# A change to a kernel

A Trainium2 kernel in Tile. Each change is traced through the code before it is run; then its result is given, and at the end why.

## The inputs

From the reference program:

~~~python
D_MODEL = 1024
BATCH = 1
SEQ = 512
DEPTH = 2
N_META = 16
S5_GROUP = 16
S5_GROUPS = D_MODEL // S5_GROUP
S5_STATE = 64
N_HEADS = 16
HEAD_DIM = D_MODEL // N_HEADS
D_FF = ((8 * D_MODEL + 3 * 256 - 1) // (3 * 256)) * 256
Q_BLOCK = 128
N_A_LAYERS = DEPTH // 2
N_B_LAYERS = DEPTH - N_A_LAYERS
RMS_EPS = 1e-6
DT_MIN = 1e-3
DT_MAX = 1e-1
kernel_name = "s5_yoco_stickbreaking_hybrid"
_drawn_inputs = setup_inputs
def setup_inputs(seed: int = 0) -> dict:
    key = jax.random.key(seed)
    ks = jax.random.split(key, 24)
    f32 = jnp.float32
    G, P, C = S5_GROUPS, S5_STATE, S5_GROUP
    HD = N_HEADS * HEAD_DIM
    x = jax.random.normal(ks[0], (BATCH, SEQ, D_MODEL), f32)
    meta_tokens = jax.random.normal(ks[1], (N_META, D_MODEL), f32)
    norm_mix = 1.0 + 0.02 * jax.random.normal(ks[2], (DEPTH, D_MODEL), f32)
    norm_ffn = 1.0 + 0.02 * jax.random.normal(ks[3], (DEPTH, D_MODEL), f32)
    n_idx = jnp.arange(P, dtype=f32)
    s5_a_re = -0.5 + 0.01 * jax.random.normal(ks[4], (N_A_LAYERS, G, P), f32)
    s5_a_im = math.pi * n_idx + 0.01 * jax.random.normal(ks[5], (N_A_LAYERS, G, P), f32)
    s5_log_dt = jax.random.uniform(ks[6], (N_A_LAYERS, G), f32, math.log(DT_MIN), math.log(DT_MAX))
    s5_b_re = jax.random.normal(ks[7], (N_A_LAYERS, G, P, C), f32) * (2 * C) ** -0.5
    s5_b_im = jax.random.normal(ks[8], (N_A_LAYERS, G, P, C), f32) * (2 * C) ** -0.5
    s5_c_re = jax.random.normal(ks[9], (N_A_LAYERS, G, C, P), f32) * P ** -0.5
    s5_c_im = jax.random.normal(ks[10], (N_A_LAYERS, G, C, P), f32) * P ** -0.5
    s5_d = jax.random.normal(ks[11], (N_A_LAYERS, D_MODEL), f32)
    s5_w_glu = jax.random.normal(ks[12], (N_A_LAYERS, D_MODEL, 2 * D_MODEL), f32) * D_MODEL ** -0.5
    norm_kv = 1.0 + 0.02 * jax.random.normal(ks[13], (D_MODEL,), f32)
    w_kv = jax.random.normal(ks[14], (D_MODEL, 2 * HD), f32) * D_MODEL ** -0.5
    w_q = jax.random.normal(ks[15], (N_B_LAYERS, D_MODEL, HD), f32) * D_MODEL ** -0.5
    w_o = jax.random.normal(ks[16], (N_B_LAYERS, HD, D_MODEL), f32) * HD ** -0.5
    w_ffn_in = jax.random.normal(ks[17], (DEPTH, D_MODEL, 2 * D_FF), f32) * D_MODEL ** -0.5
    w_ffn_out = jax.random.normal(ks[18], (DEPTH, D_FF, D_MODEL), f32) * D_FF ** -0.5
    norm_final = 1.0 + 0.02 * jax.random.normal(ks[19], (D_MODEL,), f32)
    return {"x": x, "meta_tokens": meta_tokens, "norm_mix": norm_mix, "norm_ffn": norm_ffn,
            "s5_a_re": s5_a_re, "s5_a_im": s5_a_im, "s5_log_dt": s5_log_dt,
            "s5_b_re": s5_b_re, "s5_b_im": s5_b_im, "s5_c_re": s5_c_re, "s5_c_im": s5_c_im,
            "s5_d": s5_d, "s5_w_glu": s5_w_glu, "norm_kv": norm_kv, "w_kv": w_kv,
            "w_q": w_q, "w_o": w_o, "w_ffn_in": w_ffn_in, "w_ffn_out": w_ffn_out,
            "norm_final": norm_final}
def setup_inputs(seed=0):
    import zlib
    import numpy as np
    out = dict(_drawn_inputs(seed))
    spreads = {}
    factors = {'norm_mix': 5.137,
     'norm_ffn': 2.989,
     's5_a_re': 8.0,
     'norm_kv': 4.878,
     'norm_final': 2.846}
    for name, (base, spread) in spreads.items():
        noise = np.random.default_rng([zlib.crc32(name.encode()), seed]).standard_normal(out[name].shape)
        drawn = base * np.exp(spread * noise) if base else spread * noise
        out[name] = __import__('jax').numpy.asarray(drawn.astype(out[name].dtype))
    for name, factor in factors.items():
        out[name] = (out[name] * factor).astype(out[name].dtype)
    return out
~~~

## The kernel

This version passes the check below. Parts that the changes do not touch are left out, as marked.

~~~python
import math
from contextlib import ExitStack
import numpy as np
import concourse.bass as bass
import concourse.tile as tile
from concourse import mybir
from concourse._compat import with_exitstack
F32 = mybir.dt.float32
F32R = mybir.dt.float32r
BF16 = mybir.dt.bfloat16
I32 = mybir.dt.int32
ACTF = mybir.ActivationFunctionType
ALU = mybir.AluOpType
PSUM = bass.MemoryType.PSUM
DRAM = bass.MemoryType.DRAM
D = 1024
KD = D // 128
NTOK = 528
NREAL = 512
T = 8
NCH = NTOK // T
NG = 64
NPAIR = NG // 2
NST = 64
# ... lines 25 to 30 stand in the diff
EPS = 1e-6
MAGIC = 12582912.0
# ... lines 33 to 39 stand in the diff
    base = ctx.enter_context(tc.tile_pool(name="base", bufs=1))
    raw_p = ctx.enter_context(tc.tile_pool(name="wraw", bufs=3))
    wh_p = ctx.enter_context(tc.tile_pool(name="wh", bufs=3))
    wl_p = ctx.enter_context(tc.tile_pool(name="wl", bufs=3))
    rs_p = ctx.enter_context(tc.tile_pool(name="rs", bufs=1))
    x_p = ctx.enter_context(tc.tile_pool(name="xs", bufs=1))
    dram = ctx.enter_context(tc.tile_pool(name="dram", bufs=2, space=DRAM))
    h = [base.tile([128, NTOK], F32, tag=f"h{k}", name=f"h{k}") for k in range(KD)]
    gv = base.tile([128, 7, KD], F32, tag="gv", name="gv")
    ident = base.tile([128, 128], F32, tag="ident", name="ident")
    ones = base.tile([128, 128], F32, tag="ones", name="ones")
    epsc = base.tile([128, 1], F32, tag="epsc", name="epsc")
    steps = []
    def add_w(src, n, kt):
        for f in range(n):
            k0 = 0
            while k0 < kt:
# ... lines 57 to 63 stand in the diff
        steps.append((w_kv, hp, 0, KD))
        steps.append((w_q, hp, 0, KD))
        steps.append((w_kv, KD + hp, 0, KD))
    add_w(w_o, KD, KD)
    add_w(w_in1, 2 * KF, KD)
    add_w(w_out1, KD, KF)
    raws, splits = {}, {}
    state = {"load": 0, "split": 0, "use": 0}
    def w_load(n):
        while state["load"] <= min(n, len(steps) - 1):
            i = state["load"]
            src, f, k0, nk = steps[i]
            r = raw_p.tile([128, 8, 128], F32, tag="raw", name=f"raw{i}")
            sp.dma_start(out=r[:, 0:nk, :], in_=src[f, :, k0 * 128:(k0 + nk) * 128].rearrange("p (k m) -> p k m", m=128))
            raws[i] = r
            state["load"] += 1
    def w_split(n):
        while state["split"] <= min(n, len(steps) - 1):
            i = state["split"]
            w_load(i + 2)
            src, f, k0, nk = steps[i]
            r = raws.pop(i)[:, 0:nk, :]
            wh = wh_p.tile([128, 8, 128], F32R, tag="wh", name=f"wh{i}")
            wl = wl_p.tile([128, 8, 128], F32R, tag="wl", name=f"wl{i}")
            act.activation(out=wh[:, 0:nk, :], in_=r, func=ACTF.Copy)
            dve.tensor_tensor(out=wl[:, 0:nk, :], in0=r, in1=wh[:, 0:nk, :], op=ALU.subtract)
            splits[i] = (wh, wl)
            state["split"] += 1
    def w_next():
# ... lines 93 to 95 left out
        return splits.pop(i), steps[i][3], steps[i][2]
    def mm_steps(ps, xh, xl, cols, first=True, last=True):
        (wh, wl), nk, k0 = w_next()
        for k in range(nk):
            kk = k0 + k
            for j, (w, x) in enumerate(((wh, xh), (wh, xl), (wl, xh))):
                for (pc, c0, n) in cols:
                    pe.matmul(ps[pc][:, 0:n], lhsT=w[:, k, :], rhs=x[kk][:, c0:c0 + n],
                              start=(first and k == 0 and j == 0), stop=(last and k == nk - 1 and j == 2))
            yield
    def mm_tile(ps, xh, xl, cols, first=True, last=True):
        for _ in mm_steps([ps[:, 0], ps[:, 1]], xh, xl, cols, first, last):
            pass
    COLS_A = [(0, 0, 264), (1, 264, 264)]
    def x_tiles(tag, n):
        a = [x_p.tile([128, n], F32R, tag=f"{tag}h{k}", name=f"{tag}h{k}") for k in range(KD)]
        b = [x_p.tile([128, n], F32R, tag=f"{tag}l{k}", name=f"{tag}l{k}") for k in range(KD)]
        return a, b
    def split_x(k, xh, xl, n, gain):
        if gain is None:
            act.activation(out=xh[k], in_=h[k][:, 0:n], func=ACTF.Copy)
            dve.tensor_tensor(out=xl[k], in0=h[k][:, 0:n], in1=xh[k], op=ALU.subtract)
        else:
            g = gv[:, gain, k:k + 1]
            act.activation(out=xh[k], in_=h[k][:, 0:n], func=ACTF.Copy, scale=g)
            dve.scalar_tensor_tensor(out=xl[k], in0=h[k][:, 0:n], scalar=g, in1=xh[k], op0=ALU.mult, op1=ALU.subtract)
    def ssq_add(k, ssq, n, eng=None):
        e = eng or pool
        if k == 0:
            e.tensor_tensor(out=ssq, in0=h[k][:, 0:n], in1=h[k][:, 0:n], op=ALU.mult)
        else:
            sq = rs_p.tile([128, NTOK], F32, tag="sq", name="sq")
            e.tensor_tensor(out=sq[:, 0:n], in0=h[k][:, 0:n], in1=h[k][:, 0:n], op=ALU.mult)
            e.tensor_tensor(out=ssq, in0=ssq, in1=sq[:, 0:n], op=ALU.add)
# ... lines 130 to 141 stand in the diff
        v, t = tmp
        for j in range(2):
            pe.matmul(ps[j][:, 0:m], lhsT=ones, rhs=ssq[:, j * m:(j + 1) * m], start=True, stop=True)
        for j in range(2):
            dve.tensor_scalar(out=v[:, j * m:(j + 1) * m], in0=ps[j][:, 0:m], scalar1=1.0 / D, scalar2=EPS, op0=ALU.mult, op1=ALU.add)
        rn, v, t = r[:, 0:n], v[:, 0:n], t[:, 0:n]
        act.preload_act_table_set("natural_log_exp_and_others")
        act.activation(out=t, in_=v, func=ACTF.Ln)
        act.activation(out=rn, in_=t, func=ACTF.Exp, scale=-0.5)
        dve.tensor_tensor(out=t, in0=rn, in1=rn, op=ALU.mult)
        dve.tensor_tensor(out=t, in0=t, in1=v, op=ALU.mult)
        dve.tensor_scalar(out=t, in0=t, scalar1=-0.5, scalar2=1.5, op0=ALU.mult, op1=ALU.add)
        dve.tensor_tensor(out=rn, in0=rn, in1=t, op=ALU.mult)
        return r
    sp.dma_start(out=gv, in_=gvec)
    dve.memset(ones, 1.0)
# ... lines 158 to 173 stand in the diff
        rev = s5.tile([NCH, NCH], F32, tag="rev", name="rev")
        with tc.tile_pool(name="init", bufs=1) as ini:
            def sm(tag, shape=(128, NPAIR), dt=F32):
# ... lines 177 to 196 stand in the diff
                n = sm(f"{tg}n")
                p = sm(f"{tg}p")
                dve.tensor_scalar(out=x, in0=x, scalar1=-87.0, scalar2=88.0, op0=ALU.max, op1=ALU.min)
                dve.tensor_scalar(out=t, in0=x, scalar1=1.4426950408889634, scalar2=MAGIC + 127.0, op0=ALU.mult, op1=ALU.add)
                dve.tensor_scalar(out=n, in0=t, scalar1=MAGIC + 127.0, scalar2=None, op0=ALU.subtract)
                dve.scalar_tensor_tensor(out=x, in0=n, scalar=-0.693359375, in1=x, op0=ALU.mult, op1=ALU.add)
                dve.scalar_tensor_tensor(out=x, in0=n, scalar=2.12194440e-4, in1=x, op0=ALU.mult, op1=ALU.add)
                dve.tensor_scalar(out=t.bitcast(I32), in0=t.bitcast(I32), scalar1=23, scalar2=None, op0=ALU.logical_shift_left)
                dve.tensor_scalar(out=p, in0=x, scalar1=1.0 / 5040, scalar2=None, op0=ALU.mult)
                for c in (1.0 / 720, 1.0 / 120, 1.0 / 24, 1.0 / 6, 0.5, 1.0):
                    dve.scalar_tensor_tensor(out=p, in0=p, scalar=c, in1=x, op0=ALU.add, op1=ALU.mult)
                dve.scalar_tensor_tensor(out=dst, in0=p, scalar=1.0, in1=t, op0=ALU.add, op1=ALU.mult)
            dt = sm("dt")
            ang = sm("ang")
            kq = sm("kq")
            ph = sm("ph", (128, T + 1, NPAIR), I32)
            phc = sm("phc", (128, NCH, NPAIR), I32)
            pha = sm("pha", (128, NCH, NPAIR))
            hpi = sm("hpi", (128, 1))
            mg = sm("mg", (128, T + 1, NPAIR))
            xa = sm("xa")
            pool.memset(ph[:, 0, :], 0)
            pool.memset(phc[:, 0, :], 0)
            dve.memset(hpi, math.pi / 2)
# ... lines 221 to 226 stand in the diff
                dve.scalar_tensor_tensor(out=ang, in0=kq, scalar=c, in1=ang, op0=ALU.mult, op1=ALU.add)
            dve.tensor_scalar(out=ang, in0=ang, scalar1=4294967296.0 / (2 * math.pi), scalar2=2147483520.0, op0=ALU.mult, op1=ALU.min)
            dve.tensor_scalar(out=ph[:, 1, :], in0=ang, scalar1=-2147483520.0, scalar2=None, op0=ALU.max)
            def int_powers(p, cnt):
                n = 2
                while n < cnt:
                    m = min(n, cnt - n)
                    pool.tensor_tensor(out=p[:, n, :], in0=p[:, n // 2, :], in1=p[:, n // 2, :], op=ALU.add)
                    if m > 1:
                        pool.tensor_tensor(out=p[:, n + 1:n + m, :], in0=p[:, 1:m, :],
                                           in1=p[:, n:n + 1, :].to_broadcast([128, m - 1, NPAIR]), op=ALU.add)
                    n += m
# ... lines 239 to 245 stand in the diff
                m = n // 2
# ... lines 247 to 265 stand in the diff
            fi = sm("fi")
            am1 = sm("am1")
            dve.tensor_tensor(out=den, in0=are, in1=are, op=ALU.mult)
            dve.tensor_tensor(out=t0, in0=aim, in1=aim, op=ALU.mult)
            dve.tensor_tensor(out=den, in0=den, in1=t0, op=ALU.add)
            dve.reciprocal(out=den, in_=den)
            dve.tensor_scalar(out=am1, in0=pr[:, 0, 1, :], scalar1=1.0, scalar2=None, op0=ALU.subtract)
            a_i = pr[:, 1, 1, :]
            dve.tensor_tensor(out=fr, in0=am1, in1=are, op=ALU.mult)
            dve.tensor_tensor(out=t0, in0=a_i, in1=aim, op=ALU.mult)
            dve.tensor_tensor(out=fr, in0=fr, in1=t0, op=ALU.add)
            dve.tensor_tensor(out=fr, in0=fr, in1=den, op=ALU.mult)
            dve.tensor_tensor(out=fi, in0=a_i, in1=are, op=ALU.mult)
# ... lines 279 to 346 stand in the diff
            m = mtile[o % 2]
# ... lines 348 to 385 stand in the diff
            dve.tensor_tensor(out=t1, in0=v, in1=cb, op=ALU.mult)
            dve.tensor_tensor(out=t2, in0=v, in1=sb, op=ALU.mult)
            dve.tensor_tensor(out=t1[:, 0], in0=t1[:, 0], in1=t2[:, 1], op=ALU.add)
# ... lines 389 to 417 stand in the diff
            for b in range(2):
                act.activation(out=zf.rearrange("p a s -> p s a")[:, 4 * b:4 * b + 4], in_=zp[:, b, 0:4 * NCH].rearrange("p (s a) -> p s a", s=4), func=ACTF.Gelu_apprx_tanh)
# ... lines 420 to 438 stand in the diff
        m = n // 2
        with ExitStack() as fx:
            hp_ = fx.enter_context(tc.tile_pool(name="hid", bufs=1))
            ft = fx.enter_context(tc.tile_pool(name="ft", bufs=2))
            psum = fx.enter_context(tc.tile_pool(name="psF", bufs=4, space=PSUM))
            def bank2(name):
                return psum.tile([128, 2, 512], F32, tag="b2", name=name)
# ... lines 446 to 448 left out
            for f in range(KF):
                if len(cols) == 2:
                    pg, pu = bank2("pg"), bank2("pu")
                    mm_tile(pg, xh, xl, cols)
                    mm_tile(pu, xh, xl, cols)
                    ga, ua = pg[:, :, 0:m], pu[:, :, 0:m]
                    shp = lambda t: t.rearrange("p (a b) -> p a b", a=2)
                else:
                    pgu = bank2("pgu")
# ... lines 458 to 461 left out
                if rstd is None:
                    rp = bank2("rp")
                    rstd = make_rstd([rp[:, 0], rp[:, 1]], ssq, n, [ft.tile([128, n], F32, tag=x, name=x) for x in ("g", "s")])
                rv = shp(rstd[:, 0:n])
                g_ = ft.tile([128, n], F32, tag="g", name="g")
                s_ = ft.tile([128, n], F32, tag="s", name="s")
                dve.tensor_tensor(out=shp(g_), in0=ga, in1=rv, op=ALU.mult)
                act.activation(out=s_, in_=g_, func=ACTF.Silu)
                pool.tensor_tensor(out=s_, in0=s_, in1=rstd[:, 0:n], op=ALU.mult)
                dve.tensor_tensor(out=shp(s_), in0=shp(s_), in1=ua, op=ALU.mult)
                act.activation(out=hh[f], in_=s_, func=ACTF.Copy)
                dve.tensor_tensor(out=hl[f], in0=s_, in1=hh[f], op=ALU.subtract)
            for d in range(KD):
                ps = bank2("po")
                c = cols
                mm_tile(ps, hh, hl, c, True, False)
                mm_tile(ps, hh, hl, c, False, False)
                mm_tile(ps, hh, hl, c, False, True)
                if len(cols) == 2:
                    hv = h[d][:, 0:n].rearrange("p (a b) -> p a b", a=2)
                    dve.tensor_tensor(out=hv, in0=hv, in1=ps[:, :, 0:m], op=ALU.add)
# ... lines 483 to 494 left out
    with ExitStack() as ax:
        ac = ax.enter_context(tc.tile_pool(name="ac", bufs=1))
        qk = ax.enter_context(tc.tile_pool(name="qk", bufs=2))
        pz = ax.enter_context(tc.tile_pool(name="pz", bufs=2, space=PSUM))
        pw = ax.enter_context(tc.tile_pool(name="pw", bufs=2, space=PSUM))
        pj = ax.enter_context(tc.tile_pool(name="pj", bufs=3, space=PSUM))
        pp = ax.enter_context(tc.tile_pool(name="pp", bufs=1, space=PSUM))
# ... lines 502 to 506 left out
        sp.dma_start(out=mtmp[:, 0:128], in_=c_mask)
# ... lines 508 to 511 left out
        of = [ac.tile([128, NREAL], F32, tag=f"of{k}", name=f"of{k}") for k in range(KD)]
# ... lines 513 to 517 left out
        def proj_k(hp):
            ps = [bank(pj, "pj"), bank(pj, "pj")]
            yield from mm_steps(ps, kvh, kvl, COLS_A)
            if not rb:
                rp = [bank(pz, "z"), bank(pz, "z")]
                rb.append(make_rstd(rp, ssq2, NTOK, [ac.tile([128, NTOK], F32, tag=x, name=x) for x in ("kf", "ob")]))
# ... lines 524 to 532 left out
        def proj_q(hp):
            ps = bank(pj, "pj")
# ... lines 535 to 546 left out
        def proj_v(hp):
            ps = [bank(pj, "pj"), bank(pj, "pj")]
# ... lines 549 to 556 left out
            s0 = vp0.rearrange("p (k e x) -> p k e x", k=4, e=2)
            s1 = vp1[0:16, 0:128].rearrange("p (e x) -> p e x", e=2)
# ... lines 559 to 623 left out
        def att_pv(hd):
            hp, hh_ = divmod(hd, 2)
            ps = bank(pp, "pv")
# ... lines 627 to 653 left out
        def o_steps(d):
            ps = bank(pj, "pj")
            yield from mm_steps([ps], oh, ol, [(0, 0, NREAL)])
            opend.append((d, ps))
        def all_steps():
            for hp in range(KD):
# ... lines 660 to 666 left out
                yield from proj_v(hp)
        steps_it = all_steps()
        for w in range(2 * KD + 3):
            ev = micro(w)
            for s_ in range(12):
                next(steps_it, None)
                for e in ev.get(s_, []):
                    e()
            if w == 2 * KD:
                for k in range(6):
                    osplit(k)
        for k in range(6, KD):
            osplit(k)
        for d in range(KD):
            for _ in o_steps(d):
                pass
            _, ps = opend.pop()
            dve.tensor_tensor(out=h[d][:, 0:NREAL], in0=h[d][:, 0:NREAL], in1=ps, op=ALU.add)
            ssq_add(d, ssq3, NREAL)
    x2h, x2l = x_tiles("x", NREAL)
    for d in range(KD):
# ... lines 688 to 690 left out
    with tc.tile_pool(name="fin", bufs=3) as fin, tc.tile_pool(name="psE", bufs=1, space=PSUM) as psE:
        rp = psE.tile([128, 2, 512], F32, tag="rp", name="rp")
        r = make_rstd([rp[:, 0], rp[:, 1]], ssq4, NREAL, [fin.tile([128, NREAL], F32, tag="o", name="o") for _ in range(2)])
        for d in range(KD):
            t = fin.tile([128, NREAL], F32, tag="o", name="o")
            dve.scalar_tensor_tensor(out=t, in0=h[d][:, 0:NREAL], scalar=gv[:, G_FIN, d:d + 1], in1=r[:, 0:NREAL], op0=ALU.mult, op1=ALU.mult)
            sp.dma_start(out=out[d], in_=t)
def _build(tc, *args):
    with tc.manual_schedule():
        trunk_kernel(tc, *args)
def _pack(i):
    f = np.float32
    a = {k: np.asarray(v) for k, v in i.items()}
    tok = np.concatenate([a["meta_tokens"], a["x"][0]], 0)
    c = np.ascontiguousarray
    o = {}
    o["xt"] = c(tok.reshape(NCH, T, D)[:, ::-1])
    o["xu"] = c(tok.reshape(NCH, T, NG, CH)[:, ::-1].transpose(1, 3, 2, 0).reshape(128, NG, NCH))
    o["xn"] = c(tok[::-1].T.reshape(KD, 128, NTOK).transpose(1, 0, 2))
    def gp(m):
        m = m.reshape((NPAIR, 2, NST) + m.shape[2:])
# ... lines 712 to 721 stand in the diff
    o["c_rev"] = c(np.eye(NCH, dtype=f)[::-1])
    o["c_i16"] = c(np.tile(np.eye(CH, dtype=f), (8, 1)))
    q, k = np.meshgrid(np.arange(128), np.arange(128), indexing="ij")
    o["c_mask"] = np.where(k <= q, f(-1e30), f(0)).astype(f)
    def pw(w, order=None):
        kt, n = w.shape[0] // 128, w.shape[1] // 128
        p = w.reshape(kt, 128, n, 128).transpose(2, 1, 0, 3).reshape(n, 128, kt * 128)
# ... lines 729 to 731 left out
    o["w_glu"] = pw(a["s5_w_glu"][0], inter(KD))
    o["w_in0"] = pw(a["w_ffn_in"][0], inter(KF))
    o["w_out0"] = pw(a["w_ffn_out"][0])
    o["w_kv"] = pw(a["w_kv"])
    o["w_q"] = pw(a["w_q"][0])
    o["w_o"] = pw(a["w_o"][0])
# ... lines 738 to 744 stand in the diff
    import concourse.tile as _tile
    from concourse import mybir as _mybir
    from concourse.bass_utils import run_bass_kernel_spmd as _run
    nc = _bacc.Bacc("TRN2", target_bir_lowering=False, num_devices=1)
    packed = _pack(inputs)
    arrays, args = {}, []
    for name in _ORDER:
        arrays[f"in_{name}"] = packed[name]
        args.append(nc.dram_tensor(f"in_{name}", packed[name].shape, _mybir.dt.float32, kind="ExternalInput").ap())
    args.append(nc.dram_tensor("out_0", (KD, 128, NREAL), _mybir.dt.float32, kind="ExternalOutput").ap())
# ... lines 755 to 758 left out
    return np.ascontiguousarray(got.reshape(D, NREAL)[:, ::-1].T)[None]
~~~

## The check

Each version is built for the chip and then run in the instruction-level simulator with its race detector on. The run must end, and the outputs must be finite and agree with the reference within bounds. A version can fail by a data race, a semaphore race, a deadlock, NaN or inf, wrong values, a read of memory that it has not written, or a refusal by the build. The simulator fills memory that was never written with NaN and refuses most reads of bytes that still belong to an earlier tile. Tile gives a tile its slot at its first write; tiles of one tag take their slots in the order in which the code first writes them, while other ready work may be reordered; a deadlock over slots is found when the kernel is built.

## Change 1, to the kernel above

~~~diff
--- before.py
+++ after.py
@@ -25,6 +25,8 @@
 CH = 16
 NH = 16
 AHEAD = 2
+N1F = 8
+N1K = 4
 HD = 64
 DFF = 2816
 KF = DFF // 128
@@ -33,7 +35,7 @@
 G_MIX0, G_FFN0, G_KV, G_MIX1, G_FFN1, G_FIN, G_D = range(7)
 OFF = {0: 0, 1: 128, 2: 256, 3: 384}
 @with_exitstack
-def trunk_kernel(ctx, tc, xt, xu, xn, prm, bw, cw, gu, gvec, c_id, c_rev, c_i16, c_mask,
+def trunk_kernel(ctx, tc, xt, xu, xn, prm, octp, gvec, c_id, c_rev, c_i16, c_mask,
                  w_glu, w_in0, w_out0, w_kv, w_q, w_o, w_in1, w_out1, out):
     nc = tc.nc
     pe, dve, act, pool, sp = nc.tensor, nc.vector, nc.scalar, nc.gpsimd, nc.sync
@@ -57,7 +59,10 @@
                 nk = min(8, kt - k0)
                 steps.append((src, f, k0, nk))
                 k0 += nk
-    add_w(w_glu, 2 * KD, KD)
+    for f in range(N1F):
+        steps.append((w_glu, f, 0, N1K))
+    for f in range(2 * KD):
+        steps.append((w_glu, f, N1K if f < N1F else 0, KD - N1K if f < N1F else KD))
     add_w(w_in0, 2 * KF, KD)
     add_w(w_out0, KD, KF)
     for hp in range(KD):
@@ -130,12 +135,6 @@
     def new_ssq(n):
         t = rs_p.tile([128, NTOK], F32, tag="ssq", name="ssq")
         return t[:, 0:n]
-    def newton_rsqrt(r, v, t):
-        dve.reciprocal(out=r, in_=r)
-        dve.tensor_tensor(out=t, in0=r, in1=r, op=ALU.mult)
-        dve.tensor_tensor(out=t, in0=t, in1=v, op=ALU.mult)
-        dve.tensor_scalar(out=t, in0=t, scalar1=-0.5, scalar2=1.5, op0=ALU.mult, op1=ALU.add)
-        dve.tensor_tensor(out=r, in0=r, in1=t, op=ALU.mult)
     def make_rstd(ps, ssq, n, tmp):
         m = n // 2
         r = rs_p.tile([128, NTOK], F32, tag="rstd", name="rstd")
@@ -158,16 +157,18 @@
     dve.memset(epsc, EPS)
     with ExitStack() as s5x:
         s5 = s5x.enter_context(tc.tile_pool(name="s5", bufs=1))
-        psum = s5x.enter_context(tc.tile_pool(name="psA", bufs=4, space=PSUM))
+        psum = s5x.enter_context(tc.tile_pool(name="psA", bufs=3, space=PSUM))
+        pstg = s5x.enter_context(tc.tile_pool(name="psS", bufs=2, space=PSUM))
         def bank2(name):
             return psum.tile([128, 2, 512], F32, tag="b2", name=name)
+        def bank1(name):
+            return pstg.tile([128, 512], F32, tag="b1", name=name)
         ct = s5.tile([128, NPAIR, NCH], F32, tag="ct", name="ct")
         st = s5.tile([128, NPAIR, NCH], F32, tag="st", name="st")
-        dec = s5.tile([128, NPAIR, NCH], F32, tag="dec", name="dec")
-        bt = s5.tile([128, 2, NPAIR, CH], F32, tag="bt", name="bt")
-        bblk = s5.tile([128, 2, NPAIR, 32], F32, tag="bblk", name="bblk")
-        cc = s5.tile([128, 2, NPAIR, CH], F32, tag="cc", name="cc")
         pr = s5.tile([128, 2, T + 1, NPAIR], F32, tag="pr", name="pr")
+        y1 = s5.tile([128, T + 1, NPAIR, 2], F32, tag="y1", name="y1")
+        y2 = s5.tile([128, T + 1, NPAIR, 2], F32, tag="y2", name="y2")
+        m8 = s5.tile([128, NPAIR], F32, tag="m8", name="m8")
         rsu = s5.tile([128, NCH], F32, tag="rsu", name="rsu")
         dg = s5.tile([128, KD], F32, tag="dg", name="dg")
         i16 = s5.tile([128, CH], F32, tag="i16", name="i16")
@@ -177,20 +178,12 @@
                 return ini.tile(list(shape), dt, tag=tag, name=tag)
             pm = sm("pm", (128, 3, NPAIR))
             act.dma_start(out=pm, in_=prm)
-            craw = sm("craw", (128, 2, NPAIR, CH))
-            gut = sm("gut", (128, NPAIR, CH))
             xtt = sm("xtt", (NCH, T, D))
-            for j in range(2):
-                sp.dma_start(out=xtt[:, 4 * j:4 * j + 4, :], in_=xt[:, 4 * j:4 * j + 4, :])
-            act.dma_start(out=bt, in_=bw)
-            act.dma_start(out=craw, in_=cw)
-            act.dma_start(out=gut, in_=gu)
+            for j in range(4):
+                sp.dma_start(out=xtt[:, 2 * j:2 * j + 2, :], in_=xt[:, 2 * j:2 * j + 2, :])
             act.dma_start(out=ident, in_=c_id)
             act.dma_start(out=rev, in_=c_rev)
             act.dma_start(out=i16, in_=c_i16)
-            for k in range(KD):
-                sp.dma_start(out=h[k], in_=xn[:, k, :])
-            w_load(1)
             are, aim, ldt = pm[:, 0, :], pm[:, 1, :], pm[:, 2, :]
             def exp_poly(dst, x, tg):
                 t = sm(f"{tg}t")
@@ -221,6 +214,7 @@
             dve.memset(mg[:, 0, :], 1.0)
             exp_poly(dt, ldt, "ea")
             dve.tensor_tensor(out=ang, in0=dt, in1=aim, op=ALU.mult)
+            dve.tensor_tensor(out=xa, in0=dt, in1=are, op=ALU.mult)
             dve.tensor_scalar(out=kq, in0=ang, scalar1=0.15915494309189535, scalar2=MAGIC, op0=ALU.mult, op1=ALU.add)
             dve.tensor_scalar(out=kq, in0=kq, scalar1=MAGIC, scalar2=None, op0=ALU.subtract)
             for c in (-6.28125, -0.0019350051879882812, -3.0199159819e-07):
@@ -239,7 +233,6 @@
             int_powers(ph, T + 1)
             pool.tensor_copy(phc[:, 1, :], ph[:, T, :])
             int_powers(phc, NCH)
-            dve.tensor_tensor(out=xa, in0=dt, in1=are, op=ALU.mult)
             exp_poly(mg[:, 1, :], xa, "eb")
             n = 2
             while n <= T:
@@ -247,19 +240,27 @@
                 dve.tensor_tensor(out=mg[:, m + 1:n + 1, :], in0=mg[:, 1:m + 1, :],
                                   in1=mg[:, m:m + 1, :].to_broadcast([128, m, NPAIR]), op=ALU.mult)
                 n *= 2
+            ss = sm("ss", (NCH, T))
+            sqj = sm("sqj", (NCH, D))
+            def square(j):
+                act.activation(out=sqj, in_=xtt[:, j, :], func=ACTF.Square, accum_out=ss[:, j:j + 1])
             sc = float(np.nextafter(np.float32(2 * math.pi / 4294967296.0), np.float32(0)))
             cs = sm("cs", (128, T + 1, NPAIR))
             sn = sm("sn", (128, T + 1, NPAIR))
+            for j in range(3):
+                square(j)
             act.activation(out=sn, in_=ph, func=ACTF.Sin, scale=sc)
             act.activation(out=cs, in_=ph, func=ACTF.Abs)
             act.activation(out=cs, in_=cs, func=ACTF.Sin, scale=-sc, bias=hpi)
             dve.tensor_tensor(out=pr[:, 0], in0=mg, in1=cs, op=ALU.mult)
             dve.tensor_tensor(out=pr[:, 1], in0=mg, in1=sn, op=ALU.mult)
-            act.activation(out=pha, in_=phc, func=ACTF.Abs)
-            act.activation(out=ct, in_=pha.rearrange("p c a -> p a c"), func=ACTF.Sin, scale=-sc, bias=hpi)
-            act.activation(out=st, in_=phc.rearrange("p c a -> p a c"), func=ACTF.Sin, scale=sc)
-            act.activation(out=dec, in_=mg[:, T, :].unsqueeze(2).to_broadcast([128, NPAIR, NCH]), func=ACTF.Copy)
-            pool.memset(dec[:, :, 0:1], 0.0)
+            dve.tensor_copy(m8, mg[:, T, :])
+            for j in range(3, T):
+                square(j)
+            for a0, a1 in ((0, 8), (8, NPAIR)):
+                act.activation(out=pha[:, :, a0:a1], in_=phc[:, :, a0:a1], func=ACTF.Abs)
+                act.activation(out=ct[:, a0:a1], in_=pha[:, :, a0:a1].rearrange("p c a -> p a c"), func=ACTF.Sin, scale=-sc, bias=hpi)
+                act.activation(out=st[:, a0:a1], in_=phc[:, :, a0:a1].rearrange("p c a -> p a c"), func=ACTF.Sin, scale=sc)
             den = sm("den")
             t0 = sm("t0")
             fr = sm("fr")
@@ -279,68 +280,121 @@
             dve.tensor_tensor(out=t0, in0=am1, in1=aim, op=ALU.mult)
             dve.tensor_tensor(out=fi, in0=fi, in1=t0, op=ALU.subtract)
             dve.tensor_tensor(out=fi, in0=fi, in1=den, op=ALU.mult)
-            def bc(x):
-                return x.unsqueeze(2).to_broadcast([128, NPAIR, CH])
-            tcc = sm("tcc", (128, NPAIR, CH))
-            dve.tensor_tensor(out=cc[:, 0], in0=craw[:, 0], in1=bc(fr), op=ALU.mult)
-            dve.tensor_tensor(out=tcc, in0=craw[:, 1], in1=bc(fi), op=ALU.mult)
-            dve.tensor_tensor(out=cc[:, 0], in0=cc[:, 0], in1=tcc, op=ALU.subtract)
-            dve.tensor_tensor(out=cc[:, 1], in0=craw[:, 0], in1=bc(fi), op=ALU.mult)
-            dve.tensor_tensor(out=tcc, in0=craw[:, 1], in1=bc(fr), op=ALU.mult)
-            dve.tensor_tensor(out=cc[:, 1], in0=cc[:, 1], in1=tcc, op=ALU.add)
-            dve.tensor_tensor(out=bt, in0=bt, in1=gut.unsqueeze(1).to_broadcast([128, 2, NPAIR, CH]), op=ALU.mult)
-            pool.memset(bblk, 0.0)
-            pool.tensor_copy(bblk[0:64, :, :, 0:CH], bt[0:64])
-            pool.tensor_copy(bblk[64:128, :, :, CH:2 * CH], bt[64:128])
+            def fb(x):
+                return x.unsqueeze(1).to_broadcast([128, T + 1, NPAIR])
+            qr = sm("qr", (128, T + 1, NPAIR))
+            qi = sm("qi", (128, T + 1, NPAIR))
+            qt = sm("qt", (128, T + 1, NPAIR))
+            dve.tensor_tensor(out=qr, in0=pr[:, 0], in1=fb(fr), op=ALU.mult)
+            dve.tensor_tensor(out=qt, in0=pr[:, 1], in1=fb(fi), op=ALU.mult)
+            dve.tensor_tensor(out=qr, in0=qr, in1=qt, op=ALU.subtract)
+            dve.tensor_tensor(out=qi, in0=pr[:, 0], in1=fb(fi), op=ALU.mult)
+            dve.tensor_tensor(out=qt, in0=pr[:, 1], in1=fb(fr), op=ALU.mult)
+            dve.tensor_tensor(out=qi, in0=qi, in1=qt, op=ALU.add)
+            for g2 in range(2):
+                a = slice(64 * g2, 64 * g2 + 64)
+                act.activation(out=y1[0:64, :, :, g2], in_=qr[a], func=ACTF.Copy)
+                act.activation(out=y1[64:128, :, :, g2], in_=qi[a], func=ACTF.Copy, scale=-1.0)
+                act.activation(out=y2[0:64, :, :, g2], in_=qi[a], func=ACTF.Copy, scale=-1.0)
+                act.activation(out=y2[64:128, :, :, g2], in_=qr[a], func=ACTF.Copy, scale=-1.0)
             dve.tensor_tensor(out=dg, in0=gv[:, G_D, :], in1=gv[:, G_MIX0, :], op=ALU.mult)
-            ss = sm("ss", (NCH, T))
-            sqj = sm("sqj", (NCH, D))
             vv = sm("vv", (NCH, T))
             tt = sm("tt", (NCH, T))
+            rr = sm("rr", (NCH, T))
             rx = sm("rx", (NCH, T, CH))
-            for j in range(T):
-                act.activation(out=sqj, in_=xtt[:, j, :], func=ACTF.Square, accum_out=ss[:, j:j + 1])
             dve.tensor_scalar(out=vv, in0=ss, scalar1=1.0 / D, scalar2=EPS, op0=ALU.mult, op1=ALU.add)
-            act.activation(out=ss, in_=vv, func=ACTF.Sqrt)
-            newton_rsqrt(ss, vv, tt)
-            dve.tensor_copy(rx, ss.unsqueeze(2).to_broadcast([NCH, T, CH]))
-            rps = bank2("rps")
-            pe.matmul(rps[:, 0, 0:NCH], lhsT=rx.rearrange("a b c -> a (b c)"), rhs=ident[0:NCH, 0:NCH], start=True, stop=True)
-            dve.tensor_copy(rsu, rps[:, 0, 0:NCH])
+            dve.tensor_scalar(out=tt.bitcast(I32), in0=vv.bitcast(I32), scalar1=1, scalar2=None, op0=ALU.logical_shift_right)
+            dve.tensor_scalar(out=rr.bitcast(I32), in0=tt.bitcast(I32), scalar1=-1.0, scalar2=float(0x5F3759DF), op0=ALU.mult, op1=ALU.add)
+            for _ in range(3):
+                dve.tensor_tensor(out=tt, in0=rr, in1=rr, op=ALU.mult)
+                dve.scalar_tensor_tensor(out=tt, in0=tt, scalar=-0.5, in1=vv, op0=ALU.mult, op1=ALU.mult)
+                dve.scalar_tensor_tensor(out=rr, in0=tt, scalar=1.5, in1=rr, op0=ALU.add, op1=ALU.mult)
+            dve.tensor_copy(rx, rr.unsqueeze(2).to_broadcast([NCH, T, CH]))
+            rps = bank1("rps")
+            pe.matmul(rps[:, 0:NCH], lhsT=rx.rearrange("a b c -> a (b c)"), rhs=ident[0:NCH, 0:NCH], start=True, stop=True)
+            dve.tensor_copy(rsu, rps[:, 0:NCH])
         oc = s5x.enter_context(tc.tile_pool(name="oct", bufs=1))
         oc2 = s5x.enter_context(tc.tile_pool(name="oct2", bufs=2))
+        oc3 = s5x.enter_context(tc.tile_pool(name="oct3", bufs=3))
         mtile = [oc.tile([128, 8, 128], F32, tag=f"m{i}", name=f"m{i}") for i in range(2)]
-        stile = [oc.tile([128, 2, 4, NCH + 1], F32, tag=f"s{i}", name=f"s{i}") for i in range(2)]
+        stile = [oc.tile([128, 4, 2, NCH + 1], F32, tag=f"s{i}", name=f"s{i}") for i in range(2)]
         for i in range(2):
             pool.memset(mtile[i], 0.0)
             pool.memset(stile[i][:, :, :, 0:1], 0.0)
         zh, zl = x_tiles("x", NTOK)
-        oo, et, uu = {}, {}, {}
-        def pb(o, comp, s0, s1):
-            return pr[:, comp, s0:s1, 4 * o:4 * o + 4].rearrange("p s a -> p a s").unsqueeze(3).to_broadcast([128, 4, s1 - s0, CH])
-        def vb(x, o, comp, n):
-            return x[:, comp, 4 * o:4 * o + 4, :].unsqueeze(2).to_broadcast([128, 4, n, CH])
-        def tables(o):
-            u = oc2.tile([128, 8, NCH], F32, tag="u", name="u")
+        opd, uu, ett_, oo, stg, vps, ysbs = {}, {}, {}, {}, {}, {}, {}
+        def loads(o):
+            p = oc2.tile([128, 704], F32, tag="op", name="op")
+            sp.dma_start(out=p, in_=octp[o])
+            u = oc3.tile([128, 8, NCH], F32, tag="u", name="u")
             sp.dma_start(out=u, in_=xu[:, 8 * o:8 * o + 8, :])
-            ot = oc2.tile([128, 2, 4, T + 1, CH], F32, tag="ot", name="ot")
-            tmp = oc.tile([128, 4, T + 1, CH], F32, tag="tmp", name="tmp")
+            opd[o], uu[o] = p, u
+        def pb(o, comp):
+            return pr[:, comp, 1:T, 4 * o:4 * o + 4].rearrange("p s a -> p a s").unsqueeze(3).to_broadcast([128, 4, T - 1, CH])
+        def e_stage(o):
+            p = opd[o]
+            s_ = bank1("stg")
+            stg[o] = s_
+            b_ = s_[:, 0:128].rearrange("p (e q c) -> p e q c", e=2, q=4)
+            dve.tensor_tensor(out=b_, in0=p[:, 0:128].rearrange("p (e q c) -> p e q c", e=2, q=4),
+                              in1=p[:, 128:192].rearrange("p (q c) -> p q c", q=4).unsqueeze(1).to_broadcast([128, 2, 4, CH]), op=ALU.mult)
+            act.activation(out=s_[:, 128:384], in_=p[:, 192:448], func=ACTF.Copy)
+            pool.tensor_tensor(out=uu[o], in0=uu[o], in1=rsu.unsqueeze(1).to_broadcast([128, 8, NCH]), op=ALU.mult)
+            et = oc.tile([128, 2, 4, T, CH], F32, tag="e", name="e")
+            act.activation(out=et[:, :, :, 0, :], in_=b_, func=ACTF.Copy)
+            n = T - 1
+            def vb(e):
+                return b_[:, e].unsqueeze(2).to_broadcast([128, 4, n, CH])
+            ta = oc.tile([128, 4, n, CH], F32, tag="ta", name="ta")
+            tb = oc.tile([128, 4, n, CH], F32, tag="tb", name="tb")
+            dve.tensor_tensor(out=et[:, 0, :, 1:], in0=vb(0), in1=pb(o, 0), op=ALU.mult)
+            dve.tensor_tensor(out=ta, in0=vb(1), in1=pb(o, 1), op=ALU.mult)
+            pool.tensor_tensor(out=et[:, 0, :, 1:], in0=et[:, 0, :, 1:], in1=ta, op=ALU.subtract)
+            dve.tensor_tensor(out=et[:, 1, :, 1:], in0=vb(0), in1=pb(o, 1), op=ALU.mult)
+            dve.tensor_tensor(out=tb, in0=vb(1), in1=pb(o, 0), op=ALU.mult)
+            pool.tensor_tensor(out=et[:, 1, :, 1:], in0=et[:, 1, :, 1:], in1=tb, op=ALU.add)
+            return et
+        def e_trans(o, et):
+            ep = bank2("ep")
+            for e in range(2):
+                for q in range(4):
+                    pe.transpose(ep[:, e, 128 * q:128 * q + 128], et[:, e, q].rearrange("p s c -> p (s c)"), ident)
+            ett = oc.tile([128, 2, 4, 128], F32, tag="et", name="et")
+            for e in range(2):
+                act.activation(out=ett[:, e], in_=ep[:, e].rearrange("p (q m) -> p q m", q=4), func=ACTF.Copy)
+            ett_[o] = ett
+        def v_mm(o):
+            ett, u = ett_.pop(o), uu[o]
+            vp = bank2("vp")
+            for e in range(2):
+                for g in range(8):
+                    q, g2 = divmod(g, 2)
+                    pe.matmul(vp[64 * g2:64 * g2 + 64, e, q * NCH:(q + 1) * NCH], lhsT=ett[:, e, q, 64 * g2:64 * g2 + 64],
+                              rhs=u[:, g, :], start=True, stop=True)
+            vps[o] = vp
+        def o_stage(o):
+            c_ = stg.pop(o)
             n = T + 1
-            dve.tensor_tensor(out=ot[:, 0], in0=vb(cc, o, 0, n), in1=pb(o, 0, 0, n), op=ALU.mult)
-            dve.tensor_tensor(out=tmp, in0=vb(cc, o, 1, n), in1=pb(o, 1, 0, n), op=ALU.mult)
-            dve.tensor_tensor(out=ot[:, 0], in0=ot[:, 0], in1=tmp, op=ALU.subtract)
-            dve.tensor_tensor(out=ot[:, 1], in0=vb(cc, o, 0, n), in1=pb(o, 1, 0, n), op=ALU.mult)
-            tmp = oc.tile([128, 4, T + 1, CH], F32, tag="tmp", name="tmp")
-            dve.tensor_tensor(out=tmp, in0=vb(cc, o, 1, n), in1=pb(o, 0, 0, n), op=ALU.mult)
-            dve.scalar_tensor_tensor(out=ot[:, 1], in0=ot[:, 1], scalar=-1.0, in1=tmp, op0=ALU.mult, op1=ALU.subtract)
+            def xb(i):
+                return c_[:, 128 + 128 * i:256 + 128 * i].rearrange("p (g c) -> p g c", g=8).unsqueeze(2).to_broadcast([128, 8, n, CH])
+            def yb(y):
+                return y[:, :, 4 * o:4 * o + 4, :].rearrange("p s q e -> p (q e) s").unsqueeze(3).to_broadcast([128, 8, n, CH])
+            ot = oc2.tile([128, 8, n, CH], F32, tag="ot", name="ot")
+            to = oc.tile([128, 8, n, CH], F32, tag="to", name="to")
+            dve.tensor_tensor(out=ot, in0=xb(0), in1=yb(y1), op=ALU.mult)
+            dve.tensor_tensor(out=to, in0=xb(1), in1=yb(y2), op=ALU.mult)
+            pool.tensor_tensor(out=ot, in0=ot, in1=to, op=ALU.add)
             oo[o] = ot
-            rp = bank2("rp")
+        def r_mm(o):
+            ot, p = oo[o], opd.pop(o)
+            bb = p[:, 448:704].rearrange("p (g c) -> p g c", g=8)
+            rp = bank1("rp")
             for q in range(4):
-                for e in range(2):
-                    pe.matmul(rp[32 * q:32 * q + 32, 0, 0:128], lhsT=bblk[:, e, 4 * o + q, :],
-                              rhs=ot[:, e, q, 0:T, :].rearrange("p s c -> p (s c)"), start=(e == 0), stop=(e == 1))
-            rsb = oc2.tile([128, T * CH], F32, tag="rsb", name="rsb")
-            act.activation(out=rsb, in_=rp[:, 0, 0:128], func=ACTF.Copy)
+                for g2 in range(2):
+                    pe.matmul(rp[32 * q:32 * q + 32, 0:128], lhsT=bb[:, 2 * q + g2, :],
+                              rhs=ot[:, 2 * q + g2, 0:T, :].rearrange("p s c -> p (s c)"), start=(g2 == 0), stop=(g2 == 1))
+            rsb = oc.tile([128, T * CH], F32, tag="rsb", name="rsb")
+            act.activation(out=rsb, in_=rp[:, 0:128], func=ACTF.Copy, scale=gv[:, G_MIX0, o:o + 1])
             dve.scalar_tensor_tensor(out=rsb[:, 0:CH], in0=i16, scalar=dg[:, o:o + 1], in1=rsb[:, 0:CH], op0=ALU.mult, op1=ALU.add)
             rd = dram.tile([CH, 8, T * CH], F32, tag="rd", name="rd")
             sp.dma_start(out=rd.rearrange("c g k -> g c k"), in_=rsb)
@@ -348,38 +402,14 @@
             for j in range(T):
                 s = T - 1 - j
                 sp.dma_start(out=m[CH * s:CH * s + CH, :, CH * j:], in_=rd[:, :, 0:(T - j) * CH])
-            e_t = oc.tile([128, 2, 4, T, CH], F32, tag="e", name="e")
-            tmp = oc.tile([128, 4, T + 1, CH], F32, tag="tmp", name="tmp")[:, :, 0:T - 1, :]
-            n = T - 1
-            for e in range(2):
-                act.activation(out=e_t[:, e, :, 0, :], in_=bt[:, e, 4 * o:4 * o + 4, :], func=ACTF.Copy)
-            dve.tensor_tensor(out=e_t[:, 0, :, 1:], in0=vb(bt, o, 0, n), in1=pb(o, 0, 1, T), op=ALU.mult)
-            dve.tensor_tensor(out=tmp, in0=vb(bt, o, 1, n), in1=pb(o, 1, 1, T), op=ALU.mult)
-            dve.tensor_tensor(out=e_t[:, 0, :, 1:], in0=e_t[:, 0, :, 1:], in1=tmp, op=ALU.subtract)
-            dve.tensor_tensor(out=e_t[:, 1, :, 1:], in0=vb(bt, o, 0, n), in1=pb(o, 1, 1, T), op=ALU.mult)
-            tmp = oc.tile([128, 4, T + 1, CH], F32, tag="tmp", name="tmp")[:, :, 0:T - 1, :]
-            dve.tensor_tensor(out=tmp, in0=vb(bt, o, 1, n), in1=pb(o, 0, 1, T), op=ALU.mult)
-            dve.tensor_tensor(out=e_t[:, 1, :, 1:], in0=e_t[:, 1, :, 1:], in1=tmp, op=ALU.add)
-            ep = bank2("ep")
-            for e in range(2):
-                for q in range(4):
-                    pe.transpose(ep[:, e, 128 * q:128 * q + 128], e_t[:, e, q].rearrange("p s c -> p (s c)"), ident)
-            ett = oc2.tile([128, 2, 4, 128], F32, tag="et", name="et")
-            act.activation(out=ett, in_=ep.rearrange("p e (q m) -> p e q m", q=4), func=ACTF.Copy)
-            et[o] = ett
-            dve.tensor_tensor(out=u, in0=u, in1=rsu.unsqueeze(1).to_broadcast([128, 8, NCH]), op=ALU.mult)
-            uu[o] = u
-        def run(o):
-            u, ett, ot = uu.pop(o), et.pop(o), oo.pop(o)
-            vp = bank2("vp")
-            for e in range(2):
-                for g in range(8):
-                    q, g2 = divmod(g, 2)
-                    pe.matmul(vp[64 * g2:64 * g2 + 64, e, q * NCH:(q + 1) * NCH], lhsT=ett[:, e, q, 64 * g2:64 * g2 + 64],
-                              rhs=u[:, g, :], start=True, stop=True)
+        def rot(o):
+            vp = vps.pop(o)
             v = vp[:, :, 0:4 * NCH].rearrange("p e (q c) -> p e q c", q=4)
             cb = ct[:, 4 * o:4 * o + 4, :].unsqueeze(1).to_broadcast([128, 2, 4, NCH])
             sb = st[:, 4 * o:4 * o + 4, :].unsqueeze(1).to_broadcast([128, 2, 4, NCH])
+            dec = oc.tile([128, 4, NCH], F32, tag="dec", name="dec")
+            act.activation(out=dec, in_=m8[:, 4 * o:4 * o + 4].unsqueeze(2).to_broadcast([128, 4, NCH]), func=ACTF.Copy)
+            pool.memset(dec[:, :, 0:1], 0.0)
             def t4(tag):
                 return oc.tile([128, 2, 4, NCH], F32, tag=tag, name=tag)
             t1, t2 = t4("t1"), t4("t2")
@@ -389,29 +419,32 @@
             dve.tensor_tensor(out=t1[:, 1], in0=t1[:, 1], in1=t2[:, 0], op=ALU.subtract)
             w = t4("w")
             for e in range(2):
-                dve.tensor_tensor_scan(out=w[:, e].rearrange("p a c -> p (a c)"), data0=dec[:, 4 * o:4 * o + 4, :].rearrange("p a c -> p (a c)"),
+                dve.tensor_tensor_scan(out=w[:, e].rearrange("p a c -> p (a c)"), data0=dec.rearrange("p a c -> p (a c)"),
                                        data1=t1[:, e].rearrange("p a c -> p (a c)"), initial=0.0, op0=ALU.mult, op1=ALU.add)
             t1, t2 = t4("t1"), t4("t2")
             dve.tensor_tensor(out=t1, in0=w, in1=cb, op=ALU.mult)
             dve.tensor_tensor(out=t2, in0=w, in1=sb, op=ALU.mult)
             s = stile[o % 2]
-            dve.tensor_tensor(out=s[:, 0, :, 1:], in0=t1[:, 0], in1=t2[:, 1], op=ALU.subtract)
-            dve.tensor_tensor(out=s[:, 1, :, 1:], in0=t1[:, 1], in1=t2[:, 0], op=ALU.add)
+            for g2 in range(2):
+                a = slice(64 * g2, 64 * g2 + 64)
+                dve.tensor_tensor(out=s[0:64, :, g2, 1:], in0=t1[a, 0], in1=t2[a, 1], op=ALU.subtract)
+                dve.tensor_tensor(out=s[64:128, :, g2, 1:], in0=t1[a, 1], in1=t2[a, 0], op=ALU.add)
+        def y_mm(o):
+            u, ot, m, s = uu.pop(o), oo.pop(o), mtile[o % 2], stile[o % 2]
             yp = bank2("yp")
-            m = mtile[o % 2]
-            for g in range(8):
-                q, g2 = divmod(g, 2)
-                yo = yp[0:NCH, g2, 128 * q:128 * q + 128]
-                pe.matmul(yo, lhsT=u[:, g, :], rhs=m[:, g, :], start=True, stop=False)
-                for e in range(2):
-                    pe.matmul(yo, lhsT=s[64 * g2:64 * g2 + 64, e, q, 0:NCH],
-                              rhs=ot[64 * g2:64 * g2 + 64, e, q, 1:, :].rearrange("p s c -> p (s c)"),
-                              start=False, stop=(e == 1))
-            ysb = oc2.tile([NCH, T, 8, CH], F32, tag="ysb", name="ysb")
+            ysb = oc.tile([NCH, T, 8, CH], F32, tag="ysb", name="ysb")
             for b in range(2):
-                act.activation(out=ysb.rearrange("p t (q b) c -> p b q t c", b=2)[:, b], in_=yp[0:NCH, b].rearrange("p (q t c) -> p q t c", q=4, t=T), func=ACTF.Copy)
+                for g in range(4 * b, 4 * b + 4):
+                    q, g2 = divmod(g, 2)
+                    yo = yp[0:NCH, b, 128 * (g % 4):128 * (g % 4) + 128]
+                    pe.matmul(yo, lhsT=u[:, g, :], rhs=m[:, g, :], start=True, stop=False)
+                    pe.matmul(yo, lhsT=s[:, q, g2, 0:NCH], rhs=ot[:, g, 1:, :].rearrange("p s c -> p (s c)"), start=False, stop=True)
+                act.activation(out=ysb.rearrange("p t (b g) c -> p b g t c", b=2)[:, b], in_=yp[0:NCH, b].rearrange("p (g t c) -> p g t c", g=4, t=T), func=ACTF.Copy)
+            ysbs[o] = ysb
+        def z_out(o):
+            ysb = ysbs.pop(o)
             zp = bank2("zp")
-            for t in range(T):
+            for t in range(T - 1, -1, -1):
                 s_ = T - 1 - t
                 pe.transpose(zp[:, s_ // 4, (s_ % 4) * NCH:(s_ % 4 + 1) * NCH], ysb[:, t].rearrange("p g c -> p (g c)"), rev)
             zf = oc.tile([128, NCH, T], F32, tag="zf", name="zf")
@@ -420,19 +453,59 @@
             zff = zf.rearrange("p a s -> p (a s)")
             act.activation(out=zh[o], in_=zff, func=ACTF.Copy)
             dve.tensor_tensor(out=zl[o], in0=zff, in1=zh[o], op=ALU.subtract)
-        tables(0)
-        for o in range(KD):
-            if o + 1 < KD:
-                tables(o + 1)
-            run(o)
+        part = []
+        def glu1():
+            for f in range(N1F):
+                ps = bank2("pg1")
+                yield from mm_steps([ps[:, 0], ps[:, 1]], zh, zl, COLS_A)
+                t = s5.tile([128, 2, 264], F32, tag=f"part{f}", name=f"part{f}")
+                act.activation(out=t, in_=ps[:, :, 0:264], func=ACTF.Copy)
+                part.append(t)
+        g1 = glu1()
+        def fill(n):
+            for _ in range(n):
+                next(g1, None)
+        loads(0)
+        for k in range(KD):
+            sp.dma_start(out=h[k], in_=xn[:, k, :])
+        for i in range(-1, KD + 2):
+            a, b = i + 1, i - 1
+            fl = i >= N1K + 1
+            if 0 <= a < KD:
+                et = e_stage(a)
+            if 0 <= b < KD:
+                y_mm(b)
+            if 0 < a + 1 < KD:
+                loads(a + 1)
+            if fl:
+                fill(4)
+            if 0 <= a < KD:
+                e_trans(a, et)
+            if 0 <= i < KD:
+                rot(i)
+            if fl:
+                fill(4)
+            if 0 <= b < KD:
+                z_out(b)
+            if 0 <= a < KD:
+                v_mm(a)
+                o_stage(a)
+                r_mm(a)
+        fill(1000)
         ssq = new_ssq(NTOK)
         for f in range(KD):
             pv, pg = bank2("pv"), bank2("pg")
             mm_tile(pv, zh, zl, COLS_A)
             mm_tile(pg, zh, zl, COLS_A)
-            sg = oc2.tile([128, 2, 264], F32, tag="sg", name="sg")
-            act.activation(out=sg, in_=pg[:, :, 0:264], func=ACTF.Sigmoid)
-            dve.tensor_tensor(out=sg, in0=sg, in1=pv[:, :, 0:264], op=ALU.mult)
+            sg = oc3.tile([128, 2, 264], F32, tag="u", name="sg")
+            if 2 * f < N1F:
+                dve.tensor_tensor(out=part[2 * f + 1], in0=part[2 * f + 1], in1=pg[:, :, 0:264], op=ALU.add)
+                act.activation(out=sg, in_=part[2 * f + 1], func=ACTF.Sigmoid)
+                dve.tensor_tensor(out=part[2 * f], in0=part[2 * f], in1=pv[:, :, 0:264], op=ALU.add)
+                dve.tensor_tensor(out=sg, in0=sg, in1=part[2 * f], op=ALU.mult)
+            else:
+                act.activation(out=sg, in_=pg[:, :, 0:264], func=ACTF.Sigmoid)
+                dve.tensor_tensor(out=sg, in0=sg, in1=pv[:, :, 0:264], op=ALU.mult)
             pool.tensor_tensor(out=h[f], in0=h[f], in1=sg.rearrange("p a b -> p (a b)"), op=ALU.add)
             ssq_add(f, ssq, NTOK)
     def ffn(xh, xl, n, cols, ssq, gain_out, ssq_out, xo):
@@ -712,10 +785,20 @@
         return m.transpose((1, 2, 0) + tuple(range(3, m.ndim))).reshape((128, NPAIR) + m.shape[3:])
     ldt = np.broadcast_to(a["s5_log_dt"][0][:, None], (NG, NST))
     o["prm"] = c(np.stack([gp(a["s5_a_re"][0]), gp(a["s5_a_im"][0]), gp(ldt)], 1))
-    o["bw"] = c(np.stack([gp(a["s5_b_re"][0]), gp(a["s5_b_im"][0])], 1))
-    o["cw"] = c(np.stack([gp(a["s5_c_re"][0].transpose(0, 2, 1)), gp(a["s5_c_im"][0].transpose(0, 2, 1))], 1))
+    br, bi = a["s5_b_re"][0], a["s5_b_im"][0]
+    cr, ci = a["s5_c_re"][0].transpose(0, 2, 1), a["s5_c_im"][0].transpose(0, 2, 1)
     g0 = np.broadcast_to(a["norm_mix"][0].reshape(NG, 1, CH), (NG, NST, CH))
-    o["gu"] = c(gp(g0))
+    bw = np.stack([gp(br), gp(bi)], 1)
+    gu = gp(g0)
+    def dup(x, y):
+        return np.concatenate([x.transpose(1, 0, 2), y.transpose(1, 0, 2)], 0)
+    c1, c2, b2 = dup(cr, cr), dup(ci, ci), dup(br, bi)
+    bb = np.zeros((128, NG, 2, CH), f)
+    bb[:, 0::2, 0], bb[:, 1::2, 1] = b2[:, 0::2], b2[:, 1::2]
+    o["octp"] = c(np.stack([np.concatenate([
+        bw[:, :, 4 * k:4 * k + 4].reshape(128, 128), gu[:, 4 * k:4 * k + 4].reshape(128, 64),
+        c1[:, 8 * k:8 * k + 8].reshape(128, 128), c2[:, 8 * k:8 * k + 8].reshape(128, 128),
+        bb[:, 8 * k:8 * k + 8].reshape(128, 256)], 1) for k in range(KD)]))
     vecs = [a["norm_mix"][0], a["norm_ffn"][0], a["norm_kv"], a["norm_mix"][1], a["norm_ffn"][1], a["norm_final"], a["s5_d"][0]]
     o["gvec"] = c(np.stack([v.reshape(KD, 128).T for v in vecs], 1))
     o["c_id"] = np.eye(128, dtype=f)
@@ -738,7 +821,7 @@
     o["w_in1"] = pw(a["w_ffn_in"][1], inter(KF))
     o["w_out1"] = pw(a["w_ffn_out"][1])
     return o
-_ORDER = ["xt", "xu", "xn", "prm", "bw", "cw", "gu", "gvec", "c_id", "c_rev", "c_i16", "c_mask",
+_ORDER = ["xt", "xu", "xn", "prm", "octp", "gvec", "c_id", "c_rev", "c_i16", "c_mask",
           "w_glu", "w_in0", "w_out0", "w_kv", "w_q", "w_o", "w_in1", "w_out1"]
 def kernel(**inputs):
     import concourse.bacc as _bacc
~~~

### Trace

1. Hunks, in order.
- Constants `N1F = 8`, `N1K = 4`; kernel arguments `bw, cw, gu` become `octp`.
- Weight list: eight half-K GLU steps, then sixteen GLU steps, the first eight of them starting at k0=4.
- `newton_rsqrt` removed.
- PSUM: `psA` 4 to 3 two-bank slots, new `psS` with two one-bank slots. `s5` loses `dec, bt, bblk, cc`, gains `y1, y2, m8`, later `part0..7`.
- Setup: loads cut differently, `h` loads and `w_load(1)` moved or dropped, `xa` earlier, squares earlier, `ct/st` in two pieces, `qr/qi/qt`, integer-seeded rsqrt.
- Octet stages: `loads`, `e_stage`, `e_trans`, `v_mm`, `o_stage`, `r_mm`, `rot`, `y_mm`, `z_out`, and the skewed loop with `fill`.
- GLU tail adds `part`; `sg` takes tag `u` of `oct3`.
- Host packing of `octp`, `_ORDER`.

2. Weight order. `glu1` calls `w_next` for f=0..7 with nk=4, k0=0; `fill(1000)` exhausts it before the GLU loop. That loop then calls 2f and 2f+1 in order, matching the sixteen steps. For f=0 the pair has k0=4, nk=4, so `kk` is 4..7; for f=4 the pair is 8, 9 with k0=0, nk=8. `start` uses local k==0, so the second half starts a fresh group, and `part` holds the first. `2 * f < N1F` covers f=0..3, parts 0..7. The body of `w_next` is left out, but no fixed step number is assumed in the printed code. The dropped `w_load(1)` is made up by `w_load(i + 2)` in `w_split`.

3. Does `glu1` read `zh` before it exists? The first fill is at i=5, reading tiles 0..3. `z_out(3)` runs when b=3, which is i=4. Every trip of `glu1` stays in kk 0..3. Fills run for i=5..9, two of four calls each: 40 calls for 32 yields. All parts exist before the tail.

4. PSUM capacity: 3·2 + 2·1 = 8 banks. Exactly full; `psF` opens after `s5x` closes.

5. Two-bank slots, steady trip i=1: vp(1) is live from the previous trip, yp(0) written and evacuated, ep(2), then `rot(1)` frees vp(1), zp(0), vp(2). Peak of three. With fills at i=5: vp(5), yp(4), then pg1_0 left unevacuated (its four yields end before the copy), ep(6). yp(4) is released by the ACT copies issued in `y_mm`, giving vp, pg1_0, ep: three. Second fill first evacuates pg1_0, then opens pg1_1; zp(4) and vp(6) follow. At i=6: vp(6), pg1_1, yp(5): three, and the next fill copies pg1_1 before opening pg1_2. Could a strictly cyclic slot cause a cycle at ep(6), needing vp(5)? Its only readers are the first `t1` and `t2` multiplies on Vector, which depend on ct, st and the old t1/t2, not on ep(6). No cycle closes either way.

6. One-bank slots: rps, stg0, rp0, stg1, rp1. stg0 is last read in `o_stage(0)`, before rp0's matmul; stg1 reuses what rps or stg0 freed. Alternation holds.

7. SBUF rotation. `op` (2): op0 ends in `r_mm(0)` at i=-1, op2 is loaded at i=0. `u` (3): u0 ends at `y_mm(0)`, i=1, which precedes `loads(3)`; u0,u1,u2 before that. `ot` (2): ot2 is written at i=1 after `y_mm(0)`. `mtile[0]` is refilled by `r_mm(2)` at i=1, again after `y_mm(0)`; `stile[0]` by `rot(2)` at i=2. `e`, `et`, `ysb`, `rsb`, `dec` with one slot are consumed before the next writer is issued. Last: `y_mm(7)` at i=8 finds `stile[1]` from `rot(7)` at i=7.

8. Space. New `s5` tiles add 16896 for parts, 4608 for y1/y2 and 128 for `m8`, and drop 8448+4096+8192+4096 = 24832. Octet pools: before 27328+35072 = 62400; now 42976+14848+6336 = 64160. Net change is -3200+1760, a shrink. In the setup phase craw, gut and tcc leave (8192) and qr, qi, qt and rr come (3488). No growth.

9. Operand legality of the staging bank. `b_` is written from two SBUF inputs; fp32, 4-byte. `vb(e)` and `xb(i)` are each the single PSUM input, the other being `pr` or `y`. The PSUM page of the Trainium skill says a Vector instruction may take at most one PSUM tensor; this holds. Pool touches only `uu`, `et`, `ta`, `tb`, `ot`, `to`, `dec`: SBUF all. Vector writes 0:128 and ACT writes 128:384 of one bank; the same page calls overlap a collision, but both are on one tile, whose same-bank accesses between engines are serialized. Columns 384:512 are never read.

10. Quadrants. In `rot`, `t1[a, 0]` and `t2[a, 1]` share start partition 0 or 64; only the output moves. The Vector page's hang needs two SBUF inputs in different quadrants, absent here. `qr[a]` into `y1[0:64]` is a single-input ACT copy.

11. Values of the output table. q = p·f: `qr = pr0·fr - pr1·fi`, `qi = pr0·fi + pr1·fr`. Top: cr·qr - ci·qi. Bottom: -cr·qi - ci·qr. These equal the old `ot[:,0]` and `ot[:,1]`. `stile` rows 0:64 carry real, 64:128 imaginary, so one K=128 matmul equals the former two of K=64. Written columns are 1:, column 0 is memset, read 0:NCH is covered.

12. R. `bb` has even groups in columns 0:16, odd in 16:32, so two accumulating matmuls with `g2` fill rows 32q+16g2+c. The gain left out of `bb` returns as `scale=gv[:, G_MIX0, o:o + 1]`; row 16g+c of octet o is channel 128o+16g+c, the layout of `gvec`. The skip term is added after scaling with `dg`, which already has the gain. E keeps its gain through columns 128:192.

13. Packing: 128+64+128+128+256 = 704, matching the slices 0, 128, 192, 320, 448. `dup` transposes (G,P,C) to (P,G,C), stacked to 128. Group order 8k..8k+7 agrees with (q e) in `yb`.

14. y bank order: g=4b..4b+3 at columns 128(g%4); the output view `(b g)` with b=2 restores g. Each group stops before the next `start`, so clearing bits harms no open sum. ACT reads bank 0 while PE writes bank 1.

15. rsqrt seed: shift on raw bits, then `-1·tt + 0x5F3759DF` in fp32, rounded by at most some 64 to 128 units of the last place, harmless beside a 3 percent seed. Three iterations give about 2e-3, 5e-6, then fp32 level. `vv` is positive through EPS. The shift and the arithmetic are separate instructions, so bit mode and fp32 are not mixed. Is the float immediate on an int32 tensor allowed? The Vector page says integers are converted to fp32, which is this use.

16. First-read check: `m8` copies `mg[:, T]`, completed at n=8. `xa` is formed after `dt` and `are`, and nothing rewrites either before `exp_poly`. `ss` columns 0..7 are all squared before `vv`. `ct/st` pieces 0:8 and 8:32 cover 32. `gv` is loaded before `dg`. `h` is loaded ahead of the octet loop, read only in the GLU tail.

17. Tail: `sg` has 2112 bytes like `u`; last u is gone by i=8. Adds read one PSUM operand, pv or pg. Three two-bank slots make pg of f=1 await a slot from pv or pg of f=0, whose readers were issued earlier. No loop.

18. Weighing: no fault emerges. The riskiest new access is the unevacuated `pg1` across `e_trans` and `y_mm` with three slots, closed by the first `next` of the following fill, which copies it before a new `bank2("pg1")`. Residual risk lies in unseen users of `newton_rsqrt` and builder checks on the integer seed. The forecast is a pass.

Verdict before the run: it passes the check (chance of passing: 85 in 100).

### Result

The version passed the check.

## Why change 1 passed

A near version deadlocked:

~~~text
DeadlockException: Deadlock detected!
Tile u_1006 (needed by I-1007, InstDMACopy from kernel.py::329) is waiting for a slot of tag 'u' (without tag= or offset=, a tile's tag is its name) of pool 'oct2' (bufs=2); all of that tag's slots are held by u_750, u_878.
If the tiles on a line above must be live at the same time, raise bufs= for their tag or give some of them another tag.
  line 838, in kernel: with _tile.TileContext(nc) as tc:
~~~

From that version to this one:

~~~diff
--- before.py
+++ after.py
@@ -316,4 +316,5 @@
         oc = s5x.enter_context(tc.tile_pool(name="oct", bufs=1))
         oc2 = s5x.enter_context(tc.tile_pool(name="oct2", bufs=2))
+        oc3 = s5x.enter_context(tc.tile_pool(name="oct3", bufs=3))
         mtile = [oc.tile([128, 8, 128], F32, tag=f"m{i}", name=f"m{i}") for i in range(2)]
         stile = [oc.tile([128, 4, 2, NCH + 1], F32, tag=f"s{i}", name=f"s{i}") for i in range(2)]
@@ -326,5 +327,5 @@
             p = oc2.tile([128, 704], F32, tag="op", name="op")
             sp.dma_start(out=p, in_=octp[o])
-            u = oc2.tile([128, 8, NCH], F32, tag="u", name="u")
+            u = oc3.tile([128, 8, NCH], F32, tag="u", name="u")
             sp.dma_start(out=u, in_=xu[:, 8 * o:8 * o + 8, :])
             opd[o], uu[o] = p, u
@@ -466,5 +467,4 @@
                 next(g1, None)
         loads(0)
-        loads(1)
         for k in range(KD):
             sp.dma_start(out=h[k], in_=xn[:, k, :])
@@ -476,4 +476,6 @@
             if 0 <= b < KD:
                 y_mm(b)
+            if 0 < a + 1 < KD:
+                loads(a + 1)
             if fl:
                 fill(4)
@@ -490,6 +492,4 @@
                 o_stage(a)
                 r_mm(a)
-                if a + 2 < KD:
-                    loads(a + 2)
         fill(1000)
         ssq = new_ssq(NTOK)
@@ -498,5 +498,5 @@
             mm_tile(pv, zh, zl, COLS_A)
             mm_tile(pg, zh, zl, COLS_A)
-            sg = oc2.tile([128, 2, 264], F32, tag="u", name="sg")
+            sg = oc3.tile([128, 2, 264], F32, tag="u", name="sg")
             if 2 * f < N1F:
                 dve.tensor_tensor(out=part[2 * f + 1], in0=part[2 * f + 1], in1=pg[:, :, 0:264], op=ALU.add)
~~~

The easiest place to break is the life of `u`. A tile written by `loads(o)` is last read in `y_mm(o)` by `lhsT=u[:, g, :]`, and `b = i - 1` puts that at trip o+1. `loads(a + 1)` loads octet i+2. So `loads(1)` runs at i=-1, `loads(2)` at i=0 and `loads(3)` at i=1, after `y_mm(0)` has released u0. Three tiles are live at most, and `oc3` has `bufs=3`.

The near version used `oc2` with two slots. It wrote u0 and u1 before the loop and ran `loads(a + 2)` at the end of i=-1, two trips ahead of `y_mm(0)`. The message names `u_1006`, held off by `u_750` and `u_878`; these are likely octets 7, 5 and 6. The rule comes from the message and the check's text: a tile takes its slot at its first write, in code order.

By the code order, the third slot is the edit that is needed (not run). With two slots and the new placement, `loads(7)` at i=5 still precedes the fills of that trip, and `y_mm(5)`, which releases u5, comes after them. With three slots and the old placement, `loads(7)` at the end of i=4 waits only for `y_mm(4)`, which comes ahead of the fills. In the kernel before the change, `run(o)` consumed u before `tables(o + 2)`, so two slots sufficed.

On a chip. No chip run of this version is shown, and a pass in the simulator leaves that open.

The trace in hindsight. The forecast was right. Step 7 decided it: "u0 ends at `y_mm(0)`, i=1, which precedes `loads(3)`" matches the lines that differ from the deadlocked version. Two steps contain a false statement. Step 16 says that `h` is "read only in the GLU tail"; it is first read there, and the FFN, the attention output and the final norm read it later, which does no harm because the loads come before all of these reads. Step 9: "Pool touches only `uu`, `et`, `ta`, `tb`, `ot`, `to`, `dec`"; Pool also clears `mtile` and `stile`, doubles `ph` and `phc`, and adds into `h`. All of these are SBUF, so its conclusion stands. The byte totals of step 8, the 40 calls for 32 yields in step 3 and the PSUM slots of step 5 recount correctly. Step 18 ranked `pg1` riskiest, while the near run points to `u`. The result settles its doubts on unseen users of `newton_rsqrt` and on the builder accepting the integer seed. Step 2 leaned on the left-out body of `w_next`.

To carry over. When a loop is skewed into stages, count for each rotating tag the tiles written before the oldest one's last reader in code order, including prefetches before the loop, and compare that with `bufs`; where the count is larger, check that the readers which must free a slot do not depend on anything queued behind the new tile's write, weight loads on the same queue included.
